# Paged top-k block attention merged with mLSTM, gates and projections

A Trainium2 kernel in raw Bass, and a series of changes to it. Each change is traced through the code, then its result is given.

The kernel handles 256 prompt tokens and 8 decode samples in one layer: attention, an mLSTM with four heads, gates and output projections. The main loop runs `BODY` = 64 weight chunks (four jobs of sixteen), and 40 further chunks follow. Beside the chunks, the 8 samples walk their paged caches: Pool loads key and value pages, the vector engine scores eight key pages per sample, Pool reduces a maximum into `gmax`, the scalar engine exponentiates, and the tensor engine multiplies by the value pages. Functions such as `due` and `key_page` fix the step g at which each engine does its part. Counting semaphores order the engines, for example `k_used`, `v_used`, `q_spread`, `row_spread` and `gmax_ready`.

## The inputs

The reference program's inputs, by name, type and shape:

~~~text
x_prompt: float32 [1, 256, 1024]
x_sample: float32 [8, 1, 1024]
cache_k: float32 [1, 80, 128, 8, 128]
cache_v: float32 [1, 80, 128, 8, 128]
page_table: int32 [8, 8]
state_mlstm_C: float32 [1, 8, 4, 256, 256]
state_mlstm_n: float32 [1, 8, 4, 256]
state_mlstm_m: float32 [1, 8, 4]
norm_w: float32 [1, 1024]
w_in: float32 [1, 1024, 11272]
b_gates: float32 [1, 8]
q_norm_w: float32 [1, 128]
k_norm_w: float32 [1, 128]
mh_norm_w: float32 [1, 256]
w_proj_attn: float32 [1, 1024, 1024]
w_proj_mlstm: float32 [1, 1024, 1024]
w_out: float32 [1, 1024, 1024]
~~~

## The kernel

This version passes the check below. Parts that the changes do not touch are left out, as marked.

~~~python
from contextlib import ExitStack
import numpy as np
import concourse.bass as bass
from concourse import mybir
F32 = mybir.dt.float32
F32R = mybir.dt.float32r
I32 = mybir.dt.int32
ALU = mybir.AluOpType
ACT = mybir.ActivationFunctionType
AX = mybir.AxisListType
ds = bass.ds
P = 128
LO = 32
D = 1024
SEQ = 256
NB = 8
T = SEQ + NB
KC = D // P
HEADS = 8
HD = 128
MH = 4
MHD = 256
EC = MHD // P
PAST = 1024
PAGE = 128
PAGES = PAST // PAGE
BLOCK = 256
PPB = BLOCK // PAGE
NBLK = PAST // BLOCK
TOPK = 3
ROT = HD // 4
THETA = 500000.0
EPS = 1e-6
SCALE = HD ** -0.5
BIG = 1e30
AQ, AK, AV, AZ, MQ, MK, MV, MO, MZ, GA, GM, GATES = (D * i for i in range(12))
GROUPS = [AK, MQ, MK, MV, AV, MO, AZ, MZ]
CHUNKS = 2 * len(GROUPS)
WRAW = 8
WSPLIT = 4
AHEAD = 3
LOW = AHEAD - 1
KSLOTS = 4
VSLOTS = 8
CSLOTS = NB
JOBS = 4
BLANKS = 6
C_ID, C_ONE, C_EPS, C_PICKB, C_FIRST = 0, 128, 256, 257, 288
C_ROT, C_MASK, C_TRIT, C_COS, C_SIN, C_RANK, C_END = (
    288, 416, 800, 928, 928 + T, 928 + 2 * T, 928 + 2 * T + 32)
GW = LO + MH
VG = 4
VW = D // VG
VC = 32
NNEW = MHD + VC
BODY = JOBS * CHUNKS
LAST = BODY + 5 * KC
STARTS = [2 + 10 * b for b in range(NB)]
SUMS, SELECT, SHIFT, EXP, TOTAL, GATHER = range(6)
LAGS = [(9, 10, 11, 12, 14, 20)] * (NB - 1) + [(8, 9, 10, 10, 11, 13)]
VISITS = [(13, 17)] * (NB - 2) + [(13, 14), (11, 12)]
VISIT = PAGES // 2
LOADS = [[14 + p for p in range(PAGES)]] * (NB - 2) + [[14 + p // 2 for p in range(PAGES)]]
def due(g, step):
    for b in range(NB):
        if g == STARTS[b] + LAGS[b][step]:
            return b
    return None
def key_page(g):
    for b in range(NB):
        if STARTS[b] <= g < STARTS[b] + PAGES:
            return b * PAGES + g - STARTS[b]
    return None
def value_visit(g):
    for b in range(NB):
        for p, lag in enumerate(VISITS[b]):
            if g == STARTS[b] + lag:
                return b, p
    return None
def value_loads(g):
    return [(b + 1) * PAGES + p for b in range(NB - 1) for p in range(PAGES) if g == STARTS[b] + LOADS[b][p]]
class Chain:
    def __init__(self, eng, sem):
        self.eng, self.sem, self.n = eng, sem, 0
    def link(self, ins):
        self.n += 1
        ins.then_inc(self.sem, 1)
        self.eng.wait_ge(self.sem, self.n)
    def step(self, ins):
        self.n += 1
        ins.then_inc(self.sem, 1)
    def join(self):
        self.eng.wait_ge(self.sem, self.n)
def build(nc, a, o):
    ctx = ExitStack()
    with ctx:
        def sb(name, shape, dt=F32):
            return ctx.enter_context(nc.sbuf_tensor(name, shape, dt))
        def sem(name):
            return ctx.enter_context(nc.semaphore(name))
# ... lines 101 to 108 left out
        kpages = sb("kpages", [P, KSLOTS, D])
        vlast_at = nc.sbuf_base + 4 * (VSLOTS - 1) * D
        vpages = sb("vpages", [P, VSLOTS, D])
        qT = sb("qT", [P, HEADS, T])
        mlg = sb("mlg", [P, KC, T])
        mvq = sb("mvq", [P, 2 * MHD])
        vpad = sb("vpad", [P, EC, P + VC // 2])
        ptab = sb("ptab", [1, NB * PAGES], I32)
        qbc_at = nc.sbuf_base
        qbc = sb("qbc", [P, 2, D])
# ... lines 119 to 144 left out
        nnew = sb("nnew", [P, MH, MHD // VG])
        sco = sb("sco", [P, 2, PAGES, HEADS])
        prob = sb("prob", [P, 2, PAGES * HEADS + VC])
        mlg2_at = nc.sbuf_base
        mlg2 = sb("mlg2", [P, 2, KC, T], F32R)
# ... lines 150 to 181 left out
        pj = [ctx.enter_context(nc.psum_tensor(f"pj{i}", [P, 512], F32)) for i in range(2)]
        wk = [ctx.enter_context(nc.psum_tensor(f"wk{i}", [P, 512], F32)) for i in range(4)]
        pa = [ctx.enter_context(nc.psum_tensor(f"pa{i}", [P, 512], F32)) for i in range(2)]
# ... lines 185 to 252 left out
        q_dram = nc.dram_tensor("q_dram", (NB, D), F32, kind="Internal").ap()
        rows_dram = nc.dram_tensor("rows_dram", (MH, 2 * SEQ), F32, kind="Internal").ap()
        block = ctx.enter_context(nc.Block())
        @block.sync
        def _(sp):
            def load_w(n):
                if n >= WRAW:
                    sp.wait_ge(proj, n - WRAW + 1)
                sp.dma_start(wraw[:, n % WRAW].rearrange("p k c -> p (k c)"), a["weights"][n]).then_inc(wload[n % WRAW], 16)
            def load_states(j, h):
                if j:
                    sp.wait_ge(cstore[h], 16 * j)
                sp.dma_start(cslot[:, 2 * h:2 * h + 2].rearrange("p b c e -> p (b c e)"),
                             a["states"][j, :, 2 * h * EC * MHD:2 * (h + 1) * EC * MHD]).then_inc(cload[h], 16)
# ... lines 267 to 282 left out
            for j in range(JOBS):
                for k in range(len(GROUPS)):
                    for half in range(2):
                        load_w(HEADS + CHUNKS * j + 2 * k + half)
                    if k >= 3 and k - 3 < NB // 2:
                        load_states(j, k - 3)
            for m in range(5):
                for c in range(KC):
                    load_w(HEADS + BODY + KC * m + c)
                if m == 3:
                    sp.wait_ge(k_used, KSLOTS + NB * PAGES)
                    sp.dma_start(xres[:, :, :].rearrange("p k t -> p (k t)"), a["tokens"]).then_inc(xres_load, 16)
            for first, last in ((0, 2), (2, 4), (4, 6), (6, 7), (7, 8)):
# ... lines 296 to 307 left out
        def _(pool):
            for odd in range(2):
                pool.memset(prob[:, odd, PAGES * HEADS:], 0.0).then_inc(blank, 1)
            pool.memset(qmask[:, :, :], 0.0).then_inc(blank, 1)
            pool.memset(vpad[:, :, :], 0.0).then_inc(blank, 1)
            pool.dma_start(ptab[:, :], a["page_table"].rearrange("(o b) n -> o (b n)", o=1)).then_inc(table_load, 16)
            pool.wait_ge(table_load, 16)
            def page(cache, tile, s, used):
                phys = pool.value_load(ptab[0:1, ds(s, 1)], min_val=0, max_val=cache.shape[1] - 1)
                pool.wait_ge(used, s + 1)
                src = cache[0, ds(phys, 1)].rearrange("o t h d -> t (o h d)")
                return pool.dma_start(tile, src)
            def keys(s):
                page(a["cache_k"], kpages[:, s % KSLOTS, :], s, k_used).then_inc(kload[s % KSLOTS], 16)
            def values(s):
                page(a["cache_v"], vpages[:, s % VSLOTS, :], s, v_used).then_inc(vload[s % VSLOTS], 16)
            def queries(b):
                if b >= 2:
                    pool.wait_ge(k_used, KSLOTS + PAGES * (b - 1))
                pool.dma_start(qbc[0:1, b % 2, :], q_dram[b:b + 1, :]).then_inc(q_row[b % 2], 16)
            def spread_queries(b):
                pool.wait_ge(q_row[b % 2], 16 * ((b + 1) // 2))
                nc.gpsimd.partition_broadcast(qbc[:, b % 2, :], qbc[0:1, b % 2, :]).then_inc(q_spread, 1)
                pool.wait_ge(q_spread, b + 1)
            def decay_rows(j):
                if j:
                    pool.wait_ge(n_ps, j)
                    pool.wait_ge(va_ready, j)
                    pool.wait_ge(h_ready, j)
                pool.dma_start(wt[0:1, 0:SEQ], rows_dram[j:j + 1, 0:SEQ]).then_inc(row_load, 16)
                pool.dma_start(emt[0:1, :], rows_dram[j:j + 1, SEQ:2 * SEQ]).then_inc(row_load, 16)
            def spread_rows(j):
                pool.wait_ge(row_load, 32 * (j + 1))
                nc.gpsimd.partition_broadcast(wt[:, 0:SEQ], wt[0:1, 0:SEQ]).then_inc(row_spread, 1)
                nc.gpsimd.partition_broadcast(emt, emt[0:1, :]).then_inc(row_spread, 1)
                pool.wait_ge(row_spread, 2 * (j + 1))
            def spread_values(j, c):
                pool.wait_ge(mv_ready, 2 * j + 2)
                if c >= 2:
                    pool.wait_ge(c_ready, NB * j + 2 * (c - 1))
                elif j:
                    pool.wait_ge(c_ready, NB * (j - 1) + 2 * (c + 3))
                nc.gpsimd.partition_broadcast(mvb[:, c % 2, 0:2 * MHD], mvq[c * VC:c * VC + 1, :]).then_inc(v_spread, 1)
                pool.wait_ge(v_spread, VG * j + c + 1)
            pool.wait_ge(proj, 2)
            for s in range(KSLOTS):
                keys(s)
            for s in range(VSLOTS - 1):
                values(s)
            pool.wait_ge(rows_ready, 1)
            pool.dma_start(rows_dram, rows[:, :, :].rearrange("p a t -> p (a t)")).then_inc(row_put, 16)
            pool.wait_ge(row_put, 16)
            decay_rows(0)
            spread_rows(0)
            pool.wait_ge(qs_ready, 2)
            pool.dma_start(q_dram, qs[:, :]).then_inc(q_put, 16)
            nc.gpsimd.partition_broadcast(qbc[:, 0, :], qs[0:1, :]).then_inc(q_spread, 1)
            pool.wait_ge(q_put, 16)
            queries(1)
            pool.wait_ge(q_spread, 1)
            values(VSLOTS - 1)
            for g in range(LAST):
                b = due(g, SELECT)
                if b is not None:
                    pool.wait_ge(mx_ready, b + 1)
                    nc.gpsimd.partition_all_reduce(gmax[:, b, :], mx[:, b % 2, :], P, bass.bass_isa.ReduceOp.max).then_inc(gmax_ready, 1)
                    pool.wait_ge(gmax_ready, b + 1)
                s = key_page(g)
                if s is not None:
                    if s + KSLOTS < NB * PAGES:
                        keys(s + KSLOTS)
                    if s % PAGES == 0 and 2 <= s // PAGES + 1 < NB:
                        queries(s // PAGES + 1)
                    if s % PAGES == 2 and s // PAGES + 1 < NB:
                        spread_queries(s // PAGES + 1)
                for s in value_loads(g):
                    values(s)
                if g < BODY and g % CHUNKS == 10:
                    spread_values(g // CHUNKS, 0)
                    spread_values(g // CHUNKS, 1)
                if g < BODY and g % CHUNKS in (12, 13):
                    spread_values(g // CHUNKS, g % CHUNKS - 10)
                if g % CHUNKS == 13 and g // CHUNKS + 1 < JOBS:
                    decay_rows(g // CHUNKS + 1)
                if g % CHUNKS == 14 and g // CHUNKS + 1 < JOBS:
                    spread_rows(g // CHUNKS + 1)
        @block.tensor
        def _(pe):
            mm = nc.tensor.matmul
            def tr(out, in_, rows_):
                return nc.tensor.transpose(out, in_, ident[0:rows_, 0:rows_])
            pe.wait_ge(blank, 3)
            for _ in range(BLANKS):
# ... lines 401 to 410 left out
            last.then_inc(gate_ps, 1)
            def project(bank, n, src, parts=None):
                pe.wait_ge(whi_ready, n + 1)
                q = n % WSPLIT
                if src is mrg2 and parts:
                    pe.wait_ge(wlo_ready, n + 1)
                    for k in range(KC):
                        pe.wait_ge(parts, k + 1)
                        mm(bank[:, 0:T], whi[:, q, k, :], src[:, 0, k, :], start=(k == 0), stop=False)
                        mm(bank[:, 0:T], wlo[:, n % WRAW, k, :], src[:, 0, k, :], start=False, stop=False)
                        last = mm(bank[:, 0:T], whi[:, q, k, :], src[:, 1, k, :], start=False, stop=(k == KC - 1))
                    last.then_inc(proj, 1)
                    return
                if parts:
                    for k in range(KC):
                        pe.wait_ge(xhi_ready, k // 2 + 1)
                        mm(bank[:, 0:T], whi[:, q, k, :], src[:, 0, k, :], start=(k == 0), stop=False)
                    pe.wait_ge(wlo_ready, n + 1)
                    for k in range(KC):
                        mm(bank[:, 0:T], wlo[:, n % WRAW, k, :], src[:, 0, k, :], start=False, stop=False)
                    for k in range(KC):
                        pe.wait_ge(parts, k + 1)
                        last = mm(bank[:, 0:T], whi[:, q, k, :], src[:, 1, k, :], start=False, stop=(k == KC - 1))
                    last.then_inc(proj, 1)
                    return
                for k in range(KC):
                    for g in range(2):
                        mm(bank[:, 0:T], whi[:, q, k, :], src[:, g, k, :], start=(k == 0 and g == 0), stop=False)
                pe.wait_ge(wlo_ready, n + 1)
                for k in range(KC):
                    last = mm(bank[:, 0:T], wlo[:, n % WRAW, k, :], src[:, 0, k, :], start=False, stop=(k == KC - 1))
                last.then_inc(proj, 1)
            def norm_sums(ss, ro, i, src):
                mm(ss[:, 0:T], ones, sq[:, i, :], start=True, stop=True)
                mm(ro[:, 0:T], rot, src, start=True, stop=True).then_inc(norm_ps, 1)
            for h in range(HEADS + 1):
                if h < HEADS:
                    if h >= 2:
                        pe.wait_ge(evac, h - 1)
                    project(pj[h % 2], h, xn2, parts=xlo_ready if h == 0 else None)
                if h >= 1:
                    g = h - 1
# ... lines 453 to 458 left out
            def query_rows(bank, first):
                for h in range(first, first + 4):
                    last = tr(bank[0:NB, (h - first) * P:(h - first + 1) * P], qT[:, h, SEQ:T], P)
                last.then_inc(qs_ps, 1)
            def keys_side(j, i):
                if i in (1, 3):
                    n = i // 2
                    pe.wait_ge(evac, HEADS + j * CHUNKS + n + 1)
                    if n == 0:
                        pe.wait_ge(pT_ready, 2 * j) if j else pe.wait_ge(q_ready, HEADS)
                        pe.wait_ge(attg_ready, 2 * j)
                    else:
                        pe.wait_ge(cn_ready, j) if j else pe.wait_ge(qs_ready, 2)
                        pe.wait_ge(mrs_ready, j + 1)
                    norm_sums(wk[2 * n], wk[2 * n + 1], n, kT[:, n, :])
# ... lines 474 to 502 left out
            def states_side(j, i):
# ... lines 504 to 516 left out
                if i == 8:
# ... lines 518 to 525 left out
                    for half in range(NB // VG):
                        for d in range(EC):
                            for g in range(VG):
# ... lines 529 to 531 left out
                                mm(wk[1][g * VC:(g + 1) * VC, 0:MHD], qmask[:, d, b * VC:(b + 1) * VC], cslot[:, b, d, :],
                                   start=(half == 0 and d == 0), stop=(half == 1 and d == EC - 1))
                    pe.wait_ge(w_ready, j + 1)
                    part = MHD // VG
                    for t in range(2):
                        col = SEQ - 1 if t == 0 else 383
                        for q in range(VG):
                            last = mm(wk[1][q * VC:(q + 1) * VC, NNEW:NNEW + part], wt[:, col:col + 1].broadcast_to([P, VC]),
# ... lines 540 to 568 left out
                            last = mm(wk[2][:, d * MHD:(d + 1) * MHD], mk_nat[:, t, d * P:(d + 1) * P], va[:, t, :],
                                      start=(t == 0), stop=(t == 1))
                    last.then_inc(cn_ps, 1)
                if i == 14:
                    pe.wait_ge(hst_read, j + 1)
                    pe.wait_ge(sqh_ready, j + 1)
                    for e in range(EC):
                        last = mm(wk[3][:, 0:T], ones, sq[:, e, :], start=(e == 0), stop=(e == 1))
                    last.then_inc(mln_ps, 1)
            def cache_side(g):
                b = due(g, SUMS)
                if b is not None:
                    pe.wait_ge(k_used, KSLOTS + PAGES * (b + 1))
                    pe.wait_ge(g_read, b)
                    mm(page_sums[b % 2], ones, sco[:, b % 2].rearrange("p a h -> p (a h)"), start=True, stop=True).then_inc(g_ps, 1)
                visit = value_visit(g)
                if visit is not None:
                    b = visit[0]
                    if visit[1] == 0:
                        pe.wait_ge(prob_ready, b + 1)
                        pe.wait_ge(accr_ready, b)
                    for pg in range(VISIT * visit[1], VISIT * (visit[1] + 1)):
                        s = b * PAGES + pg
                        pe.wait_ge(vload[s % VSLOTS], 16 * (s // VSLOTS + 1))
                        for q in range(VG):
                            first = pg * HEADS + q * (HEADS // VG)
                            last = mm(pv[q * VC:(q + 1) * VC, 0:VW], prob[:, b % 2, first:first + VC],
                                      vpages[:, s % VSLOTS, q * VW:(q + 1) * VW], start=(pg == 0), stop=(pg == PAGES - 1))
                        last.then_inc(v_used, 1)
            def beside(g):
                if g == 0:
                    pe.wait_ge(q_ready, HEADS)
                    query_rows(pa[1], 0)
                    query_rows(wk[2], 4)
                    pe.wait_ge(rows_ready, 1)
                    for t in range(2):
                        tr(pa[0][:, t * MH:(t + 1) * MH], gr[:, 2, t * P:(t + 1) * P], MH)
# ... lines 606 to 623 left out
            def sample_tokens():
                pe.wait_ge(ep_dve, 1)
                mm(wk[0][:, 0:64], ones, epi[:, 0, :], start=True, stop=True).then_inc(ep_ps, 1)
            def sample_totals():
                pe.wait_ge(l_read, NB)
                pe.wait_ge(ep_dve, 3)
                mm(wk[0][:, 0:64], ones, lsum[:, :, :].rearrange("p b h -> p (b h)"), start=True, stop=True).then_inc(l_ps, 1)
            def sample_values():
                pe.wait_ge(acc_put, 32 * NB)
                pe.wait_ge(mrs_ready, JOBS + 1)
                tr(wk[3][:, 0:64], arow[:, :], HEADS * NB).then_inc(acc_ps, 1)
            for i in range(5 * KC):
# ... lines 636 to 638 left out
                elif i == 2:
                    pe.wait_ge(attg_ready, 2 * JOBS)
                elif i == 3:
                    pe.wait_ge(cn_ready, JOBS)
                    pe.wait_ge(pT_ready, 2 * JOBS)
                else:
                    b = i - 4
                    pe.wait_ge(*((sg_ready, b + 1) if b < 2 * KC else (ywk, b - 2 * KC + 1) if b < 4 * KC else (ep_y, b - 4 * KC + 1)))
                if c == 0 and m == 2:
                    pe.wait_ge(a2_lo, 2)
                if c == 0 and m == 3:
                    pe.wait_ge(a2_lo, 5)
                project(banks[i % 4], HEADS + BODY + i, (xn2, xn2, mlg2, att2, mrg2)[m], parts=mrg_lo if i == 4 * KC else None)
                if i == 3:
                    sample_tokens()
                if i == 20:
                    sample_totals()
                cache_side(BODY + i)
                if i == 22:
                    sample_values()
        @block.scalar
        def _(act):
            A = nc.scalar.activation
            ch = Chain(act, act_step)
            act.sem_inc(mrs_ready, 1)
            for part in (1, 3):
                act.dma_start(xT[:, 2 * part:2 * part + 2, :].rearrange("p k t -> p (k t)"),
                              a["tokens"][:, 2 * part * T:2 * (part + 1) * T]).then_inc(boot_x[part], 16)
            nc.scalar.preload_act_table_set("natural_log_exp_and_others")
            for half in range(2):
                act.wait_ge(boot_x[2 * half], 16)
# ... lines 670 to 675 left out
            def split_hi(n):
                act.wait_ge(wload[n % WRAW], 16 * (n // WRAW + 1))
                if n >= WSPLIT:
                    act.wait_ge(proj, n + 1 - WSPLIT)
                A(whi[:, n % WSPLIT], wraw[:, n % WRAW], ACT.Copy).then_inc(whi_ready, 1)
# ... lines 681 to 689 left out
            def head_copy(n, dst, w, i):
                act.wait_ge(proj, n + 1)
                A(dst, pj[n % 2][:, 0:T], ACT.Copy, scale=w)
                A(sq[:, i, :], pj[n % 2][:, 0:T], ACT.Square).then_inc(evac, 1)
            def inv_rms(ss, dst, width):
                ch.link(A(dst, ss, ACT.Ln, scale=1.0 / width, bias=epsc))
                return A(dst, dst, ACT.Exp, scale=-0.5)
            for h in range(HEADS + 1):
                if h == 0:
# ... lines 699 to 709 left out
                if h >= 1:
# ... lines 711 to 714 left out
                    inv_rms(wk[2 * (g % 2)][:, 0:T], rs[:, g % 2, :], HD).then_inc(rs_ready, 1)
            def fade_states(j, pair):
                act.wait_ge(qc_ps, j + 1)
                for b in (2 * pair, 2 * pair + 1):
                    A(cslot[:, b], cslot[:, b], ACT.Copy, scale=bcg[:, 0, j, b:b + 1]).then_inc(fade_ready, 1)
            def store_states(j, h):
                act.wait_ge(c_ready, NB * j + 2 * h + 2)
                act.dma_start(o["C_s"][j, :, 2 * h * EC * MHD:2 * (h + 1) * EC * MHD],
                              cslot[:, 2 * h:2 * h + 2].rearrange("p b c e -> p (b c e)")).then_inc(cstore[h], 16)
            def cache_probs(b):
                act.wait_ge(pm_ready, b + 1)
                A(probs[:, b % 2], probs[:, b % 2], ACT.Exp, scale=SCALE).then_inc(prob_ready, 1)
            def gather(b):
                act.wait_ge(v_used, VSLOTS + PAGES * (b + 1))
                act.wait_ge(acc_put, 32 * b)
                A(accr[:, :], pv[:, 0:VW], ACT.Copy).then_inc(accr_ready, 1)
            def put_rows(b):
                act.wait_ge(accr_ready, b + 1)
                for odd in range(2):
                    act.dma_start(arow[ds(NB * odd + b, VG, step=2 * NB), :], accr[ds(odd, VG, step=VC), odd * HD:(odd + 1) * HD]).then_inc(acc_put, 16)
            def output_gate(j):
                act.wait_ge(evac, HEADS + (j + 1) * CHUNKS)
                A(zraw[:, 1], zraw[:, 1], ACT.Silu).then_inc(sig_ready, 1)
                act.wait_ge(mln_ps, j + 1)
                act.wait_ge(mlg_ready, j)
                inv_rms(wk[3][:, 0:T], mrs[:, :], MHD).then_inc(mrs_ready, 1)
            for g in range(BODY):
# ... lines 742 to 813 left out
                else:
                    dst = (mqT, mkT, rawT, vT)[i // 2 - 1][:, i % 2, :] if i < 10 else zraw[:, (2, 0, 1)[i // 2 - 5], i % 2, :]
                    act.wait_ge(proj, n + 1)
                    if i in (6, 7):
                        A(vpad[:, i - 6, ds(0, NB, step=VC // 2)], pj[n % 2][:, SEQ:T], ACT.Copy)
                    A(dst, pj[n % 2][:, 0:T], ACT.Copy, scale=MHD ** -0.5 if i // 2 == 2 else 1.0).then_inc(evac, 1)
                split_hi(n + AHEAD)
                b = due(g, GATHER)
                if b is not None:
                    put_rows(b)
                if i == 1:
# ... lines 825 to 828 left out
                    A(wt[:, SEQ:384], wt[:, SEQ:384], ACT.Exp, bias=u[1]).then_inc(w_ready, 1)
                if i == 0 and j:
                    output_gate(j - 1)
                if g == 1:
# ... lines 833 to 843 left out
                if i in (13, 14):
                    store_states(j, i - 13)
                if i == 0 and j:
                    store_states(j - 1, 2)
                if i == 1 and j:
                    store_states(j - 1, 3)
            banks = [pj[0], pj[1], wk[1], wk[2]]
            for i in range(5 * KC):
# ... lines 852 to 858 left out
                if i == 1:
                    store_states(JOBS - 1, 3)
                b = due(BODY + i, EXP)
                if b is not None:
                    cache_probs(b)
                b = due(BODY + i, GATHER)
                if b is not None:
                    gather(b)
                if b is not None:
                    put_rows(b)
                if i in (3, 5):
                    for s in cstore:
                        act.wait_ge(s, 16 * JOBS)
                    act.wait_ge(mlg_ready, JOBS)
                    part = slice(0, 4) if i == 3 else slice(4, 8)
                    A(mlg2[:, 0, part], mlg[:, part, :], ACT.Copy).then_inc(a2_hi, 1)
                if i == 5:
                    act.wait_ge(ep_dve, 1)
                    act.dma_start(o["k_s"], kTs[:, :, :].rearrange("p h b -> p (h b)")).then_inc(st_misc, 16)
                    act.dma_start(o["v_s"], vTs[:, :, :].rearrange("p h b -> p (h b)")).then_inc(st_misc, 16)
                    act.wait_ge(nso_ready, JOBS)
                    act.dma_start(o["n_s"], nT[:, :, :, :].rearrange("p j c b -> p (j c b)")).then_inc(st_ns, 16)
                    act.wait_ge(n_ready, JOBS)
                    act.dma_start(o["n_p"], nnew[ds(0, VG, step=VC), :, :].rearrange("p j c -> p (j c)")).then_inc(st_n, 16)
                    act.wait_ge(st_k, 16 * JOBS)
                if i == 19:
                    act.wait_ge(ep_dve, 3)
                    A(epi[:, 4:6, :], epi[:, 4:6, :], ACT.Exp, scale=SCALE).then_inc(ep_act, 1)
                if i in (16, 17):
                    act.wait_ge(proj, HEADS + BODY + 2 * KC)
                    part = slice(0, 4) if i == 16 else slice(4, 8)
                    A(att2[:, 0, part, 0:SEQ], qT[:, part, 0:SEQ], ACT.Copy).then_inc(a2_hi, 1)
                if m < 2:
                    act.wait_ge(proj, n + 1)
                    A((sga, sgm)[m][:, c, :], banks[i % 4][:, 0:T], ACT.Sigmoid).then_inc(sg_ready, 1)
                elif m == 3:
                    act.wait_ge(ywk, KC + c + 1)
                    A(mrg2[:, 0, c, :], sgm[:, c, :], ACT.Copy).then_inc(mrg_hi, 1)
        @block.vector
        def _(dve):
            V = nc.vector
            ch = Chain(dve, dve_step)
            def split_lo(n):
                dve.wait_ge(whi_ready, n + 1)
                V.tensor_tensor(wlo[:, n % WRAW], wraw[:, n % WRAW], whi[:, n % WSPLIT], ALU.subtract).then_inc(wlo_ready, 1)
            dve.sem_inc(v_used, VSLOTS)
            for half in range(2):
                dve.wait_ge(boot_x[2 * half + 1], 16)
# ... lines 907 to 913 left out
            def x_lo(p):
                dve.wait_ge(xhi_ready, p + 1)
                V.tensor_tensor(xn2[:, 1, 2 * p:2 * p + 2, :], xT[:, 2 * p:2 * p + 2, :], xn2[:, 0, 2 * p:2 * p + 2, :],
                                ALU.subtract).then_inc(xlo_ready, 2)
# ... lines 918 to 924 left out
            dve.wait_ge(blank, 4)
            ch.step(V.memset(gpad[:, NBLK:, :], 3.0e38))
            ch.step(V.memset(pairs[:, :, 0:NBLK - 1, :], 0.0))
            dve.wait_ge(gate_raw, 2)
            V.scalar_tensor_tensor(out=gr[:, 3, :], in0=gr[:, 1, :], scalar=-1.0, in1=gr[:, 1, :], op0=ALU.mult, op1=ALU.min).then_inc(gate_e, 1)
            for n in range(1, AHEAD):
                split_lo(n)
            def rope_norm(x, r, ro, done):
                ch.step(V.tensor_tensor(hT[:, 0, :], ro[:, 0:T], sin, ALU.mult))
                ch.link(V.tensor_tensor(x, x, cos, ALU.mult))
                ch.link(V.tensor_tensor(x, x, hT[:, 0, :], ALU.add))
                V.tensor_tensor(x, x, r, ALU.mult).then_inc(done, 1)
            for h in range(HEADS):
                if h + AHEAD < HEADS + LOW:
                    split_lo(h + AHEAD)
                if h == 1:
                    dve.wait_ge(gate_ln, 1)
                    ch.link(V.tensor_scalar(gr[:, 1, :], gr[:, 1, :], 0.0, None, ALU.min))
                    ch.link(V.tensor_tensor(gr[:, 1, :], gr[:, 1, :], gr[:, 3, :], ALU.subtract))
                    ch.link(V.tensor_tensor_scan(gr[:, 3, 0:SEQ], ones[0:MH, 0:1].broadcast_to([MH, SEQ]), gr[:, 1, 0:SEQ], 0.0, ALU.mult, ALU.add))
# ... lines 945 to 958 left out
            def opening(g):
                if g == 0:
# ... lines 961 to 971 left out
                    ch.step(V.tensor_tensor(gN[:, 4, :], gN[:, 0, :], msnew[:, :], ALU.subtract))
                    V.tensor_scalar(gN[:, 5, :], msnew[:, :], -1.0, None, ALU.mult).then_inc(wN_in, 1)
                if g == 2:
                    dve.wait_ge(wN_ready, 1)
# ... lines 976 to 981 left out
            def score_page(s):
                b, pg = s // PAGES, s % PAGES
                if pg == 0:
                    dve.wait_ge(q_spread, b + 1)
                dve.wait_ge(kload[s % KSLOTS], 16 * (s // KSLOTS + 1))
                for h in range(HEADS):
                    k = kpages[:, s % KSLOTS, h * HD:(h + 1) * HD]
                    last = V.tensor_tensor_reduce(k, k, qbc[:, b % 2, h * HD:(h + 1) * HD], 1.0, 0.0, ALU.mult, ALU.add,
                                                  sco[:, b % 2, pg, h:h + 1])
                last.then_inc(k_used, 1)
# ... lines 992 to 1004 left out
            def cache_side(g):
                b = due(g, SELECT)
                if b is not None:
                    select(b)
                b = due(g, SHIFT)
                if b is not None:
                    dve.wait_ge(gmax_ready, b + 1)
                    if b >= 2:
                        dve.wait_ge(l_read, b - 1)
                        dve.wait_ge(v_used, VSLOTS + PAGES * (b - 1))
                    V.tensor_tensor(probs[:, b % 2], sco[:, b % 2],
                                    gmax[:, b, :].unsqueeze(1).broadcast_to([P, PAGES, HEADS]), ALU.subtract).then_inc(pm_ready, 1)
                b = due(g, TOTAL)
                if b is not None:
                    dve.wait_ge(prob_ready, b + 1)
                    V.tensor_reduce(lsum[:, b, :], probs[:, b % 2].rearrange("p a h -> p h a"), AX.X, ALU.add).then_inc(l_read, 1)
# ... lines 1021 to 1051 left out
            def new_states(j, bs):
                for b in bs:
                    dve.wait_ge(fade_ready, NB * j + b + 1)
                    dve.wait_ge(v_spread, VG * j + b // 2 + 1)
                    row = mvb[:, b // 2 % 2, b % 2 * MHD:(b % 2 + 1) * MHD]
                    for d in range(EC):
                        last = V.scalar_tensor_tensor(out=cslot[:, b, d, :], in0=row, scalar=kc[:, d, b:b + 1], in1=cslot[:, b, d, :],
                                                      op0=ALU.mult, op1=ALU.add)
                    last.then_inc(c_ready, 1)
            def states_side(j, i):
                if i == 0:
                    dve.wait_ge(row_spread, 2 * (j + 1))
                    blocks = decay[:, :, :].rearrange("p w t -> p (w t)")[:, 0:2 * SEQ].rearrange("p (i t) -> p i t", i=2)[:, :, 0:P]
                    V.tensor_tensor(blocks, wt[:, 0:SEQ].rearrange("p (i t) -> p i t", i=2), triT.unsqueeze(1).broadcast_to([P, 2, P]),
# ... lines 1066 to 1119 left out
            def round_end(j):
                new_states(j, (6, 7))
            def round_close(j):
                dve.wait_ge(sig_ready, 3 * j + 3)
                dve.wait_ge(mrs_ready, j + 2)
                dve.wait_ge(hmo_ready, j + 1)
                for e in range(EC):
                    ch.step(V.scalar_tensor_tensor(out=hT[:, e, :], in0=hT[:, e, :], scalar=mhw[:, e:e + 1], in1=mrs[:, :],
                                                   op0=ALU.mult, op1=ALU.mult))
                ch.join()
                V.tensor_tensor(mlg[:, 2 * j:2 * j + 2, :], hT[:, :, :], zraw[:, 1], ALU.mult).then_inc(mlg_ready, 1)
            for g in range(BODY):
# ... lines 1132 to 1139 left out
                if i:
                    split_lo(HEADS + g + LOW)
                if i == 1 and j:
                    round_close(j - 1)
                keys_side(j, i)
                if key_page(g) is not None:
                    score_page(key_page(g))
            E = [epi[:, i, :].rearrange("p (h b) -> p h b", h=HEADS) for i in range(8)]
            hb = "p b h -> p h b"
            def token_scores():
                dve.wait_ge(ep_ps, 1)
                ch.link(V.tensor_copy(E[1], wk[0][:, 0:64].rearrange("p (h b) -> p h b", h=HEADS)))
                ch.link(V.tensor_tensor(E[2], E[1], gmax[:, :, :].rearrange(hb), ALU.max))
                ch.step(V.tensor_tensor(E[4], gmax[:, :, :].rearrange(hb), E[2], ALU.subtract))
                ch.link(V.tensor_tensor(E[5], E[1], E[2], ALU.subtract))
                dve.sem_inc(ep_dve, 2)
            def merged_samples():
                dve.wait_ge(ep_act, 1)
                dve.wait_ge(l_ps, 1)
                ch.link(V.tensor_tensor(E[6], wk[0][:, 0:64].rearrange("p (b h) -> p h b", b=NB), E[4], ALU.mult))
                ch.link(V.tensor_tensor(E[6], E[6], E[5], ALU.add))
                ch.step(V.tensor_tensor(E[3], vTs[:, :, :], E[5], ALU.mult))
                ch.link(V.reciprocal(E[6], E[6]))
            def merged_values():
                dve.wait_ge(acc_ps, 1)
                ch.link(V.tensor_tensor(E[7], wk[3][:, 0:64].rearrange("p (h b) -> p h b", h=HEADS), E[4], ALU.mult))
                ch.link(V.tensor_tensor(E[7], E[7], E[3], ALU.add))
                ch.link(V.tensor_tensor(E[7], E[7], E[6], ALU.mult))
                ch.link(V.tensor_tensor(qT[:, :, SEQ:T], qT[:, :, SEQ:T], E[7], ALU.mult))
                ch.link(V.tensor_copy(att2[:, 0, :, SEQ:T], qT[:, :, SEQ:T]))
                V.tensor_tensor(att2[:, 1, :, SEQ:T], qT[:, :, SEQ:T], att2[:, 0, :, SEQ:T], ALU.subtract).then_inc(a2_lo, 1)
            banks = [pj[0], pj[1], wk[1], wk[2]]
            for i in range(5 * KC + 1):
# ... lines 1173 to 1175 left out
                if 3 * KC < i <= 4 * KC:
                    k = i - 3 * KC - 1
                    dve.wait_ge(mrg_hi, k + 1)
                    V.tensor_tensor(mrg2[:, 1, k, :], sgm[:, k, :], mrg2[:, 0, k, :], ALU.subtract).then_inc(mrg_lo, 1)
                if i == 0:
                    round_end(JOBS - 1)
                if i == 1:
                    round_close(JOBS - 1)
                if i == 2:
                    V.tensor_tensor(E[0], qTs[:, :, :], kTs[:, :, :], ALU.mult).then_inc(ep_dve, 1)
                cache_side(BODY + i)
                if key_page(BODY + i) is not None:
                    score_page(key_page(BODY + i))
                if i == 23:
                    merged_values()
                if i == 18:
                    token_scores()
                if i in (4, 6):
                    part = slice(0, 4) if i == 4 else slice(4, 8)
                    dve.wait_ge(a2_hi, i // 2 - 1)
                    V.tensor_tensor(mlg2[:, 1, part], mlg[:, part, :], mlg2[:, 0, part], ALU.subtract).then_inc(a2_lo, 1)
                if i in (17, 18):
                    part = slice(0, 4) if i == 17 else slice(4, 8)
                    dve.wait_ge(a2_hi, i - 14)
                    V.tensor_tensor(att2[:, 1, part, 0:SEQ], qT[:, part, 0:SEQ], att2[:, 0, part, 0:SEQ], ALU.subtract).then_inc(a2_lo, 1)
                if m == 2:
                    dve.wait_ge(proj, HEADS + BODY + i + 1)
                    dve.wait_ge(sg_ready, KC + c + 1)
                    V.tensor_tensor(sgm[:, c, :], banks[i % 4][:, 0:T], sgm[:, c, :], ALU.mult).then_inc(ywk, 1)
                elif m == 3:
                    dve.wait_ge(proj, HEADS + BODY + i + 1)
# ... lines 1207 to 1216 left out
def two_sided(x):
    out = np.zeros((x.shape[0], GW), np.float32)
    out[:, 0:MH], out[:, LO:GW] = x[:, 0:MH], x[:, MH:2 * MH]
    return out
def constants():
    c = np.zeros((P, C_END), np.float32)
# ... lines 1223 to 1228 left out
    r = np.arange(P)
    later = np.where(r[None, :] <= r[:, None], 0.0, -BIG)
    c[:, C_MASK:C_MASK + P] = later
    c[:, C_MASK + SEQ:C_MASK + 384] = later
    c[:, C_TRIT:C_TRIT + P] = later.T
    pos = np.concatenate([np.arange(SEQ), np.full(NB, PAST)]).astype(np.float32)
    inv = (THETA ** (-(np.arange(half, dtype=np.float64) * 2.0) / ROT)).astype(np.float32)
    ang = (inv[:, None] * pos[None, :]).astype(np.float64)
    c[:, C_COS:C_COS + T] = 1.0
    for s in range(2):
        c[s * half:(s + 1) * half, C_COS:C_COS + T] = np.cos(ang)
        c[s * half:(s + 1) * half, C_SIN:C_SIN + T] = np.sin(ang)
    c[:, C_RANK:C_RANK + 32] = 2 * BIG * (TOPK - 0.5 - np.repeat(np.arange(NBLK)[::-1], HEADS))[None, :]
    c[:, C_EPS] = EPS
    for b in range(NB):
        c[VC * (b % VG) + b // VG, C_PICKB + b] = 1.0
    return c
_INS = ["cache_k", "cache_v", "page_table", "state_mlstm_m"]
_OUTS = [("y", (P, KC * T)), ("k_p", (JOBS, P, 2, SEQ)), ("v_p", (JOBS, P, 2 * 256)),
# ... lines 1248 to 1250 left out
def weight_chunks(w_in, w_proj_mlstm, w_proj_attn, w_out):
    cuts = [w_in[:, AQ + 256 * n:AQ + 256 * (n + 1)] for n in range(4)]
    cuts += [w_in[:, g + 256 * j:g + 256 * (j + 1)] for j in range(JOBS) for g in GROUPS]
    for w in (w_in[:, GA:GA + D], w_in[:, GM:GM + D], w_proj_mlstm, w_proj_attn, w_out):
        cuts += [w[:, 256 * n:256 * (n + 1)] for n in range(4)]
    return np.concatenate([c.reshape(KC, P, 2, P).transpose(2, 1, 0, 3).reshape(2, P, KC * P) for c in cuts])
def kernel(**inputs):
    import concourse.bacc as _bacc
# ... lines 1259 to 1261 left out
    for name in _INS:
        x = np.ascontiguousarray(inputs[name])
        arrays[f"in_{name}"] = x
        a[name] = nc.dram_tensor(f"in_{name}", x.shape, mybir.dt.from_np(x.dtype), kind="ExternalInput").ap()
    def cols(name):
        return np.ascontiguousarray(inputs[name]).reshape(-1, P).T
    w_in = np.ascontiguousarray(inputs["w_in"])[0]
    C = np.ascontiguousarray(inputs["state_mlstm_C"])[0].reshape(NB, MH, EC, P, MHD)
# ... lines 1270 to 1280 left out
    for name, x in laid_out.items():
        x = np.ascontiguousarray(x)
        arrays[f"in_{name}"] = x
        a[name] = nc.dram_tensor(f"in_{name}", x.shape, F32, kind="ExternalInput").ap()
    for name, shape in _OUTS:
        o[name] = nc.dram_tensor(f"out_{name}", shape, F32, kind="ExternalOutput").ap()
# ... lines 1287 to 1301 left out
~~~

## The check

Each version is built for the chip and then run in the instruction-level simulator with its race detector on. The run must end, and the outputs must be finite and agree with the reference within bounds. A version can fail by a data race (a PSUM bank conflict among them), a semaphore race, a deadlock, NaN or inf, wrong values, a read of memory that it has not written, or a refusal by the build. The simulator fills memory that was never written with NaN and refuses most reads of bytes that still belong to an earlier tile.

## Change 1, to the kernel above

This one passes the check and is taken as given; some later changes start from it.

~~~diff
--- before.py
+++ after.py
@@ -55,30 +55,20 @@
 NNEW = MHD + VC
 BODY = JOBS * CHUNKS
 LAST = BODY + 5 * KC
-STARTS = [2 + 10 * b for b in range(NB)]
-SUMS, SELECT, SHIFT, EXP, TOTAL, GATHER = range(6)
-LAGS = [(9, 10, 11, 12, 14, 20)] * (NB - 1) + [(8, 9, 10, 10, 11, 13)]
-VISITS = [(13, 17)] * (NB - 2) + [(13, 14), (11, 12)]
-VISIT = PAGES // 2
-LOADS = [[14 + p for p in range(PAGES)]] * (NB - 2) + [[14 + p // 2 for p in range(PAGES)]]
-def due(g, step):
-    for b in range(NB):
-        if g == STARTS[b] + LAGS[b][step]:
-            return b
+START, PERIOD = 2, 9
+SUMS, SELECT, SHIFT, EXP, VALUES, TOTAL, GATHER = 9, 10, 11, 12, 13, 14, 20
+def due(g, lag):
+    b, left = divmod(g - START - lag, PERIOD)
+    return b if left == 0 and 0 <= b < NB else None
+def key_page(g):
+    b, pg = divmod(g - START, PERIOD)
+    return b * PAGES + pg if 0 <= b < NB and pg < PAGES else None
+def value_pair(g):
+    for p in range(PAGES // 2):
+        b = due(g, VALUES + 2 * p)
+        if b is not None:
+            return b, p
     return None
-def key_page(g):
-    for b in range(NB):
-        if STARTS[b] <= g < STARTS[b] + PAGES:
-            return b * PAGES + g - STARTS[b]
-    return None
-def value_visit(g):
-    for b in range(NB):
-        for p, lag in enumerate(VISITS[b]):
-            if g == STARTS[b] + lag:
-                return b, p
-    return None
-def value_loads(g):
-    return [(b + 1) * PAGES + p for b in range(NB - 1) for p in range(PAGES) if g == STARTS[b] + LOADS[b][p]]
 class Chain:
     def __init__(self, eng, sem):
         self.eng, self.sem, self.n = eng, sem, 0
@@ -328,7 +318,6 @@
             def spread_queries(b):
                 pool.wait_ge(q_row[b % 2], 16 * ((b + 1) // 2))
                 nc.gpsimd.partition_broadcast(qbc[:, b % 2, :], qbc[0:1, b % 2, :]).then_inc(q_spread, 1)
-                pool.wait_ge(q_spread, b + 1)
             def decay_rows(j):
                 if j:
                     pool.wait_ge(n_ps, j)
@@ -340,7 +329,6 @@
                 pool.wait_ge(row_load, 32 * (j + 1))
                 nc.gpsimd.partition_broadcast(wt[:, 0:SEQ], wt[0:1, 0:SEQ]).then_inc(row_spread, 1)
                 nc.gpsimd.partition_broadcast(emt, emt[0:1, :]).then_inc(row_spread, 1)
-                pool.wait_ge(row_spread, 2 * (j + 1))
             def spread_values(j, c):
                 pool.wait_ge(mv_ready, 2 * j + 2)
                 if c >= 2:
@@ -380,8 +368,11 @@
                         queries(s // PAGES + 1)
                     if s % PAGES == 2 and s // PAGES + 1 < NB:
                         spread_queries(s // PAGES + 1)
-                for s in value_loads(g):
-                    values(s)
+                pair = value_pair(g)
+                if pair is not None:
+                    for s in range(pair[0] * PAGES + 2 * pair[1] + VSLOTS, pair[0] * PAGES + 2 * pair[1] + VSLOTS + 2):
+                        if s < NB * PAGES:
+                            values(s)
                 if g < BODY and g % CHUNKS == 10:
                     spread_values(g // CHUNKS, 0)
                     spread_values(g // CHUNKS, 1)
@@ -581,13 +572,13 @@
                     pe.wait_ge(k_used, KSLOTS + PAGES * (b + 1))
                     pe.wait_ge(g_read, b)
                     mm(page_sums[b % 2], ones, sco[:, b % 2].rearrange("p a h -> p (a h)"), start=True, stop=True).then_inc(g_ps, 1)
-                visit = value_visit(g)
-                if visit is not None:
-                    b = visit[0]
-                    if visit[1] == 0:
+                pair = value_pair(g)
+                if pair is not None:
+                    b = pair[0]
+                    if pair[1] == 0:
                         pe.wait_ge(prob_ready, b + 1)
                         pe.wait_ge(accr_ready, b)
-                    for pg in range(VISIT * visit[1], VISIT * (visit[1] + 1)):
+                    for pg in (2 * pair[1], 2 * pair[1] + 1):
                         s = b * PAGES + pg
                         pe.wait_ge(vload[s % VSLOTS], 16 * (s // VSLOTS + 1))
                         for q in range(VG):
@@ -651,7 +642,7 @@
                 project(banks[i % 4], HEADS + BODY + i, (xn2, xn2, mlg2, att2, mrg2)[m], parts=mrg_lo if i == 4 * KC else None)
                 if i == 3:
                     sample_tokens()
-                if i == 20:
+                if i == 18:
                     sample_totals()
                 cache_side(BODY + i)
                 if i == 22:
@@ -881,7 +872,7 @@
                     act.wait_ge(n_ready, JOBS)
                     act.dma_start(o["n_p"], nnew[ds(0, VG, step=VC), :, :].rearrange("p j c -> p (j c)")).then_inc(st_n, 16)
                     act.wait_ge(st_k, 16 * JOBS)
-                if i == 19:
+                if i == 14:
                     act.wait_ge(ep_dve, 3)
                     A(epi[:, 4:6, :], epi[:, 4:6, :], ACT.Exp, scale=SCALE).then_inc(ep_act, 1)
                 if i in (16, 17):
@@ -1188,7 +1179,7 @@
                     score_page(key_page(BODY + i))
                 if i == 23:
                     merged_values()
-                if i == 18:
+                if i == 12:
                     token_scores()
                 if i in (4, 6):
                     part = slice(0, 4) if i == 4 else slice(4, 8)
~~~

## Change 2, on top of change 1

~~~diff
--- before.py
+++ after.py
@@ -318,6 +318,7 @@
             def spread_queries(b):
                 pool.wait_ge(q_row[b % 2], 16 * ((b + 1) // 2))
                 nc.gpsimd.partition_broadcast(qbc[:, b % 2, :], qbc[0:1, b % 2, :]).then_inc(q_spread, 1)
+                pool.wait_ge(q_spread, b + 1)
             def decay_rows(j):
                 if j:
                     pool.wait_ge(n_ps, j)
@@ -329,6 +330,7 @@
                 pool.wait_ge(row_load, 32 * (j + 1))
                 nc.gpsimd.partition_broadcast(wt[:, 0:SEQ], wt[0:1, 0:SEQ]).then_inc(row_spread, 1)
                 nc.gpsimd.partition_broadcast(emt, emt[0:1, :]).then_inc(row_spread, 1)
+                pool.wait_ge(row_spread, 2 * (j + 1))
             def spread_values(j, c):
                 pool.wait_ge(mv_ready, 2 * j + 2)
                 if c >= 2:
~~~

The change puts back Pool's waits on `q_spread` in `spread_queries` and on `row_spread` in `spread_rows`, leaving the fixed-period schedule as it is. Two things are to be checked: whether the two waits order each broadcast before all later Pool work that depends on it, and whether the `v_used` waits in `values` under the paired schedule can be met without a cycle between Pool and tensor engine.

`q_spread` rises once before the loop and once per `spread_queries(b)` for b = 1 to 7, so `pool.wait_ge(q_spread, b + 1)` asks for exactly the broadcast just issued. `row_spread` rises twice per `spread_rows(j)`, and the wait is for 2(j + 1). The sources were already waited for through `q_row` and `row_load`, so both counts can be reached, and Pool issues nothing further until the broadcasts are complete.

`v_used` starts at 8 from `dve.sem_inc(v_used, VSLOTS)` and rises once per value page used. At pair (b, p) Pool calls `values` for pages 8b + 2p + 8 and the next, which needs `v_used` up to 8b + 2p + 10: the two pages that the tensor engine uses at the same g. Those two were loaded before the loop for b = 0, or nine steps earlier at pair (b - 1, p). The tensor engine's `prob_ready` wait goes back through EXP at lag 12 and SHIFT at lag 11 to Pool's reduction at lag 10, while values start at lag 13. `accr_ready` at b comes from GATHER of batch b - 1, at lag 11 of batch b. Every such link of the tensor engine points to an earlier step, so no circle forms.

Verdict: it passes the check.

Result: the version passed the check.

## Change 3, on top of change 2

~~~diff
--- before.py
+++ after.py
@@ -330,7 +330,6 @@
                 pool.wait_ge(row_load, 32 * (j + 1))
                 nc.gpsimd.partition_broadcast(wt[:, 0:SEQ], wt[0:1, 0:SEQ]).then_inc(row_spread, 1)
                 nc.gpsimd.partition_broadcast(emt, emt[0:1, :]).then_inc(row_spread, 1)
-                pool.wait_ge(row_spread, 2 * (j + 1))
             def spread_values(j, c):
                 pool.wait_ge(mv_ready, 2 * j + 2)
                 if c >= 2:
~~~

The change removes Pool's wait on `row_spread` at the end of `spread_rows` and keeps the one on `q_spread`. Two things are to be checked: whether the waits on `n_ps`, `va_ready` and `h_ready` in `decay_rows` imply that both earlier broadcasts have finished before `wt` and `emt` are overwritten, and whether every reader of the spread rows is itself ordered after `row_spread` reaches `2 * (j + 1)`.

`spread_rows(0)` runs before the loop, and `spread_rows(j + 1)` at g = 16j + 14. `decay_rows(1)`, `decay_rows(2)` and `decay_rows(3)` rewrite row 0 at g = 13, 29 and 45. Besides `n_ps`, `va_ready` and `h_ready`, Pool has by then waited for later broadcasts of its own: `spread_values(j, 0)` and `spread_values(j, 1)` at g = 10, 26 and 42 end in `pool.wait_ge(v_spread, VG * j + c + 1)`. By the Trainium skill's GPSIMD reference, each core finishes its share of one instruction before the next, and an instruction completes when all eight cores have. A completed `spread_values` broadcast thus leaves neither row broadcast open, and the DMA into `wt` and `emt` follows both.

The deleted line held only Pool's issue. Both `.then_inc(row_spread, 1)` remain, two per j, and `row_spread` reaches 2(j + 1) only when both broadcasts of j are complete. On the vector engine `states_side` at `i == 0` opens with `dve.wait_ge(row_spread, 2 * (j + 1))` before it reads `wt[:, 0:SEQ]`. Pool itself reads `wt` and `emt` only in `spread_rows`, from row 0, behind `row_load`.

Verdict: it passes the check.

Result: the version passed the check.

## Change 4, on top of change 1

~~~diff
--- before.py
+++ after.py
@@ -318,6 +318,7 @@
             def spread_queries(b):
                 pool.wait_ge(q_row[b % 2], 16 * ((b + 1) // 2))
                 nc.gpsimd.partition_broadcast(qbc[:, b % 2, :], qbc[0:1, b % 2, :]).then_inc(q_spread, 1)
+                pool.wait_ge(q_spread, b + 1)
             def decay_rows(j):
                 if j:
                     pool.wait_ge(n_ps, j)
@@ -359,7 +360,6 @@
                 if b is not None:
                     pool.wait_ge(mx_ready, b + 1)
                     nc.gpsimd.partition_all_reduce(gmax[:, b, :], mx[:, b % 2, :], P, bass.bass_isa.ReduceOp.max).then_inc(gmax_ready, 1)
-                    pool.wait_ge(gmax_ready, b + 1)
                 s = key_page(g)
                 if s is not None:
                     if s + KSLOTS < NB * PAGES:
~~~

The change restores Pool's wait on `q_spread` in `spread_queries` and removes its wait on `gmax_ready` after `partition_all_reduce`; the `row_spread` wait stays absent. Two things are to be checked: whether every reader of `gmax` and every rewrite of `mx[:, b % 2]` is ordered after the reduction by another wait, and whether `decay_rows` overwrites `wt` and `emt` only after the previous broadcasts finish.

Each SHIFT waits `dve.wait_ge(gmax_ready, b + 1)` before reading `gmax[:, b, :]`, and the SHIFT of batch 7 at g = 76 precedes `token_scores`. The next `select` on the same half of `mx` is batch b + 2, at lag 28 of batch b against lag 11 for that wait. The data of `gmax` and `mx` is thus ordered. `decay_rows(1)` at g = 13 follows the `v_spread` waits of g = 10, raised by broadcasts issued after `spread_rows(0)`, so that place also holds.

At g = 12, `due(g, SELECT)` gives batch 0 and Pool issues `partition_all_reduce` over 128 partitions of `mx[:, 0, :]`. In the same step `g % CHUNKS` is 12, so `spread_values(0, 2)` issues a broadcast from `mvq[64:65, :]`. Between them stand waits for `k_used`, `mv_ready` and `c_ready`, none raised by the reduction; the last awaited Pool completion is `v_spread` at 2. The Trainium skill's GPSIMD reference says consecutive Pool instructions are no barrier between Q7 cores. Core 4 can still be reading its partitions 64 to 79 for the reduction while the broadcast fetches the row on partition 64, which another core may do: the extended reach of core 0, for one, includes them. Two cores can then read the same partitions unordered.

Verdict: it fails with a data race.

Result: the version failed with a data race.

~~~text
RaceCondition: Serialization hazard (Pool instruction with Q7 core 4 reading SBUF partitions 64-79 then Pool instruction with Q7 core 0 reading SBUF partitions 64-79): the earlier instruction is Pool instruction #44 and engine Pool is only synchronized with Pool instructions through #41 when the current instruction issues; two Q7 cores both reading, or both writing, the same 16 SBUF partitions at the same time can corrupt data and hang the Pool engine (seen on trn2 hardware). Make the Pool engine wait for the earlier instruction's completion before it issues the current one.
Earlier instruction:
[cut]
~~~
